# A change to a kernel

A Trainium2 kernel in Tile for eight cores. Each change is traced through the code before it is run; then its result is given, and at the end why.

## The inputs

From the reference program:

~~~python
D_MODEL = 1024
BATCH = 1
SEQ = 512
DEPTH = 2
CHUNK = 64
EPS = 1e-6
NEG_INF = -1e30
N_BRANCH = 3
BR_WIDTH = 512
SGU_BLOCK = 128
SGU_GROUPS = 8
SGU_GROUP_DIM = BR_WIDTH // SGU_GROUPS
MLA_HEADS = 8
MLA_NOPE = 64
MLA_ROPE = 32
MLA_V = 64
MLA_QK = MLA_NOPE + MLA_ROPE
MLA_Q_RANK = 256
MLA_KV_RANK = 128
ROPE_BASE = 10000.0
Q_BLOCK = 128
CA_HEADS = 8
CA_HEAD_DIM = BR_WIDTH // CA_HEADS
LEFT_CHUNKS = 8
BAND = (LEFT_CHUNKS + 1) * CHUNK
REL_CLIP = 128
IN_WIDTHS = (BR_WIDTH, BR_WIDTH, BR_WIDTH,
             MLA_Q_RANK, MLA_KV_RANK, MLA_ROPE, BR_WIDTH,
             BR_WIDTH, BR_WIDTH, BR_WIDTH, BR_WIDTH,
             N_BRANCH * D_MODEL)
D_IN = sum(IN_WIDTHS)
kernel_name = "hybrid_sgu_mla_chunkattn_streaming"
_drawn_inputs = setup_float32
def setup_float32(seed: int = 0) -> dict:
    key = jax.random.key(0)
    ks = jax.random.split(key, 16)
    f32 = jnp.float32
    L, D = DEPTH, D_MODEL
    nrm = lambda k, shape, s: jax.random.normal(k, shape, f32) * s
    return {
        "x": jax.random.normal(ks[0], (BATCH, SEQ, D), f32),
        "w_in": nrm(ks[1], (L, D, D_IN), D ** -0.5),
        "pre_g": 1.0 + nrm(ks[2], (L, D), 0.1),
        "post_g": 1.0 + nrm(ks[3], (L, D), 0.1),
        "sgu_ln_g": 1.0 + nrm(ks[4], (L, BR_WIDTH), 0.1),
        "sgu_ln_b": nrm(ks[5], (L, BR_WIDTH), 0.02),
        "sgu_w": nrm(ks[6], (L, SGU_GROUPS, SGU_BLOCK, SGU_BLOCK), SGU_BLOCK ** -0.5),
        "sgu_b": 1.0 + nrm(ks[7], (L, SGU_GROUPS, SGU_BLOCK), 0.1),
        "mla_q_norm_g": 1.0 + nrm(ks[8], (L, MLA_Q_RANK), 0.1),
        "mla_kv_norm_g": 1.0 + nrm(ks[9], (L, MLA_KV_RANK), 0.1),
        "mla_w_uq": nrm(ks[10], (L, MLA_Q_RANK, MLA_HEADS * MLA_QK), MLA_Q_RANK ** -0.5),
        "mla_w_ukv": nrm(ks[11], (L, MLA_KV_RANK, MLA_HEADS * (MLA_NOPE + MLA_V)), MLA_KV_RANK ** -0.5),
        "ca_rel_bias": nrm(ks[12], (L, CA_HEADS, 2 * REL_CLIP + 1), 0.5),
        "w_branch": nrm(ks[13], (L, N_BRANCH, BR_WIDTH, D), BR_WIDTH ** -0.5),
        "gate_b": nrm(ks[14], (L, N_BRANCH, D), 0.1),
        "w_out": nrm(ks[15], (L, D, D), D ** -0.5),
    }
def setup_float32(seed=0):
    import zlib
    import numpy as np
    out = dict(_drawn_inputs(seed))
    spreads = {}
    factors = {'sgu_ln_b': 4.672, 'mla_q_norm_g': 4.733, 'mla_kv_norm_g': 2.946}
    for name, (base, spread) in spreads.items():
        noise = np.random.default_rng([zlib.crc32(name.encode()), seed]).standard_normal(out[name].shape)
        drawn = base * np.exp(spread * noise) if base else spread * noise
        out[name] = __import__('jax').numpy.asarray(drawn.astype(out[name].dtype))
    for name, factor in factors.items():
        out[name] = (out[name] * factor).astype(out[name].dtype)
    return out
def setup_inputs():
    return {k: jnp.asarray(v).astype(jnp.bfloat16) for k, v in setup_float32(0).items()}
~~~

## The kernel

This version passes the check below.

~~~python
import numpy as np
import concourse.bass as bass
from concourse import mybir
BF = mybir.dt.bfloat16
F32 = mybir.dt.float32
H16 = mybir.dt.float16
AF = mybir.ActivationFunctionType
ALU = mybir.AluOpType
AX = mybir.AxisListType
W = ("core_a", "core_b", "hbm")
G = [list(range(8))]
EPS = 1e-6
DEPTH = 4
L = 2
OFF = dict(u=0, v=512, za=1024, lat=1536, zb=1952, q=2464, k=2976, vc=3488, zc=4000, g=4512)
def input_shard_spec():
    return {
        "x": (None, W, None),
        "sgu_w": (None, W, None, None),
        "sgu_b": (None, W, None),
        "sgu_ln_g": (None, W),
        "sgu_ln_b": (None, W),
        "mla_w_uq": (None, None, W),
        "mla_w_ukv": (None, None, W),
        "ca_rel_bias": (None, W, None),
    }
def _consts():
    import ml_dtypes
    bf = ml_dtypes.bfloat16
    eye = np.eye(128, dtype=np.float32)
    anti = eye[::-1].copy()
    mask = np.zeros((128, 128), np.float32)
    mask[:64, 64:] = -1e30
    cb = np.concatenate([eye, anti, mask], axis=1).astype(bf)
    i = np.arange(128)
    pair = (i[:, None] % 64 == i[None, :] % 64).astype(np.float32)
    inv = (np.float32(10000.0) ** (-np.arange(16, dtype=np.float32) / np.float32(16))).astype(np.float32)
    ang = (np.arange(512, dtype=np.float32)[:, None] * inv[None, :]).astype(np.float32)
    cos, sin = np.cos(ang), np.sin(ang)
    tok = np.concatenate([cos, cos, -sin, sin], axis=1).astype(np.float32)
    ch = (np.concatenate([cos.T, cos.T, -sin.T, sin.T], axis=0) * 96 ** -0.5).astype(np.float32)
    return cb, pair, tok, ch
def kernel(tc, ins, outs):
    nc = tc.nc
    cb_np, pair_np, tok_np, ch_np = _consts()
    cb_d = nc.inline_tensor(cb_np, name="cst_bf")
    pair_d = nc.inline_tensor(pair_np, name="cst_pair")
    tok_d = nc.inline_tensor(tok_np, name="cst_tok")
    ch_d = nc.inline_tensor(ch_np, name="cst_ch")
    sp = nc.sync
    act = nc.scalar
    dve = nc.vector
    pool_e = nc.gpsimd
    pe = nc.tensor
    pid = nc.sync.partition_id()
    import contextlib
    with contextlib.ExitStack() as st:
        st.enter_context(nc.allow_non_contiguous_dma(reason="small strided parameter loads"))
        P = st.enter_context(tc.sbuf_pool(name="persist", bufs=1))
        Wk = st.enter_context(tc.sbuf_pool(name="work", bufs=2))
        W3 = st.enter_context(tc.sbuf_pool(name="work3", bufs=3))
        W1 = st.enter_context(tc.sbuf_pool(name="work1", bufs=1))
        ps_big = st.enter_context(tc.psum_pool(name="ps_big", bufs=2))
        ps_pv = st.enter_context(tc.psum_pool(name="ps_pv", bufs=1))
        ps_s = st.enter_context(tc.psum_pool(name="ps_s", bufs=2))
        ps_pt = st.enter_context(tc.psum_pool(name="ps_pt", bufs=2))
        ps_o = st.enter_context(tc.psum_pool(name="ps_o", bufs=1))
        st.enter_context(tc.manual_schedule(engines={mybir.EngineType.PE, mybir.EngineType.DVE, mybir.EngineType.Activation, mybir.EngineType.Pool, mybir.EngineType.SP}))
        def T(shape, dt, name):
            return P.tile(shape, dt, name=name)
        def big(name, dt=F32, shape=(128, 512)):
            return ps_big.tile(list(shape), dt, name=name, tag="big")
        wz = T([128, 128], BF, "wz")
        dve.memset(wz[:], 0.0)
        x0 = T([128, 512], BF, "x0")
        cb = T([128, 384], BF, "cb")
        pgr = T([16, 128], BF, "pgr")
        pair = T([128, 128], F32, "pair")
        for h in range(2):
            sp.dma_start(out=x0[h * 64:(h + 1) * 64, :], in_=ins["x"][0, :, h * 512:(h + 1) * 512])
        act.dma_start(out=cb[:], in_=cb_d[:, :])
        act.dma_start(out=pgr[:], in_=ins["pre_g"].rearrange("l (k p) -> (l k) p", p=128))
        act.dma_start(out=pair[:], in_=pair_d[:, :])
        warm_act = T([128, 1], F32, "warm_act")
        act.activation(warm_act[:], wz[:, 0:1], AF.Exp)
        ident, anti, mask = cb[:, 0:128], cb[:, 128:256], cb[:, 256:384]
        ones = T([64, 128], BF, "ones")
        dve.memset(ones[:], 1.0)
        mhalf = T([128, 8], F32, "mhalf")
        dve.memset(mhalf[:], -0.5)
        invn = T([128, 1], F32, "invn")
        dve.memset(invn[0:64, :], 1.0 / 256)
        dve.memset(invn[64:128, :], 1.0 / 128)
        def warm(t, n, cols=512):
            for _ in range(n):
                pe.matmul(t[:, 0:cols], wz[:], wz[:].unsqueeze(1).to_broadcast((128, cols // 128, 128)), start=True, stop=True)
        lat0 = big("lat")
        warm(lat0, 6)
        preg = T([128, L, 8], BF, "preg")
        ident16 = T([128, 128], H16, "ident16")
        w = ins["w_in"]
        wlat, whead, wg, wbr, wout = {}, {}, {}, {}, {}
        par = {}
        chain = []
        hold = []
        def ld(out, in_):
            x = sp.dma_start(out=out, in_=in_)
            while hold:
                tc.add_manual_dep(x.ins, hold.pop().ins.name, mybir.DependencyInfo(mybir.DependencyClass.Sync, mybir.DependencyReason.DATA), reason="weights behind an exchange")
            if len(chain) >= DEPTH:
                tc.add_manual_dep(x.ins, chain[-DEPTH].ins.name, mybir.DependencyInfo(mybir.DependencyClass.Sync, mybir.DependencyReason.DATA), reason="weight queue depth")
            chain.append(x)
            return x
        def load_lat(l):
            wlat[l] = T([128, 8, 416], BF, f"wlat{l}")
            src = w[l, :, OFF["lat"]:OFF["lat"] + 416].rearrange("(k p) c -> p k c", p=128)
            for k in (0, 2, 4, 6):
                ld(wlat[l][:, k:k + 2, :], src[:, k:k + 2, :])
        def load_head(l, names):
            if l not in whead:
                whead[l] = T([128, 8, 512], BF, f"whead{l}")
            for nm in names:
                i = ["q", "k", "u", "za", "zb", "zc", "v", "vc"].index(nm)
                ld(whead[l][:, :, i * 64:(i + 1) * 64],
                   w[l, :, bass.ds(pid * 64 + OFF[nm], 64)].rearrange("(k p) c -> p k c", p=128))
        def load_gate(l):
            wg[l] = T([128, 8, 384], BF, f"wg{l}")
            for k in (0, 2, 4, 6):
                ld(wg[l][:, k:k + 2, :], w[l, k * 128:(k + 2) * 128, bass.ds(pid * 384 + OFF["g"], 384)].rearrange("(k p) c -> p k c", p=128))
        def load_br(l, n):
            wbr[l, n] = T([128, 4, 1024], BF, f"wbr{l}_{n}")
            src = ins["w_branch"][l, n].rearrange("(R i1 i0) d -> i1 R i0 d", R=8, i1=4)
            for i1 in range(4):
                ld(wbr[l, n][:, i1, :], src[i1])
        def load_out(l):
            wout[l] = W1.tile([128, 8, 1024], BF, name="wout")
            for k in range(8):
                ld(wout[l][:, k, :], ins["w_out"][l, k * 128:(k + 1) * 128, :])
        def sm(name, shape, src, dt=BF):
            t = T(shape, dt, name)
            sp.dma_start(out=t[:], in_=src)
            return t
        load_head(0, ["q", "k"])
        tokcs = T([128, 64], F32, "tokcs")
        sp.dma_start(out=tokcs[64:128, :], in_=tok_d[bass.ds(pid * 64, 64), :])
        scr = nc.dram_tensor("relx", [L, 512], BF)
        rel = ins["ca_rel_bias"]
        sp.dma_start(out=scr[:, 0:257], in_=rel[:, 0, :])
        sp.dma_start(out=scr[:, 257:512].unsqueeze(2), in_=rel[:, 0, 256:257].unsqueeze(2).to_broadcast((L, 255, 1)))
        rc_a = sm("relc", [128, L], rel[:, 0, 256:257].rearrange("l o -> o l").to_broadcast((128, L)))
        qng = sm("qng", [128, L, 2], ins["mla_q_norm_g"].rearrange("l (k p) -> p l k", p=128))
        kvg = sm("kvg", [128, L], ins["mla_kv_norm_g"].rearrange("l p -> p l"))
        H_a = T([128, L, 2, 128], BF, "hank")
        wuq_a = T([128, L, 2, 128], BF, "wuq")
        wukv_a = T([128, L, 128], BF, "wukv")
        ws_a = T([128, L, 128], BF, "ws")
        chcs = T([128, 512], F32, "chcs")
        lnb_a = T([128, L, 64], BF, "lnb")
        sgb_a = T([64, L, 128], BF, "sgb")
        lng_a = T([64, L], BF, "lng")
        gb_a = T([128, L, 3], BF, "gb")
        pg_a = T([128, L, 512], BF, "postg")
        gbf = ins["gate_b"].rearrange("l n d -> l (n d)")
        def load_hank(l):
            sp.dma_start(out=H_a[:, l, :, :], in_=bass.AP(tensor=scr[:, :].tensor, offset=1 + 512 * l, ap=[[1, 128], [128, 2], [1, 128]]))
        def load_up(l):
            sp.dma_start(out=wuq_a[:, l, :, 0:96], in_=ins["mla_w_uq"][l].rearrange("(k p) c -> p k c", p=128))
            sp.dma_start(out=wukv_a[:, l, :], in_=ins["mla_w_ukv"][l])
        def load_ws(l):
            sp.dma_start(out=ws_a[:, l, :], in_=ins["sgu_w"][l, 0])
        def load_post(l):
            for h in range(2):
                sp.dma_start(out=pg_a[h * 64:(h + 1) * 64, l, :], in_=ins["post_g"][l:l + 1, h * 512:(h + 1) * 512].to_broadcast((64, 512)))
        def load_after(l):
            if l == 0:
                load_head(0, ["vc", "v"])
                load_hank(0)
                load_lat(0)
                load_head(0, ["u", "za"])
                load_up(0)
                sp.dma_start(out=chcs[64:128, :], in_=ch_d[:, :])
                load_head(0, ["zb", "zc"])
                load_ws(0)
                sp.dma_start(out=lnb_a[:], in_=ins["sgu_ln_b"][:, :].unsqueeze(0).to_broadcast((128, L, 64)))
                sp.dma_start(out=sgb_a[:], in_=ins["sgu_b"].rearrange("l o t -> o l t").to_broadcast((64, L, 128)))
                sp.dma_start(out=lng_a[:], in_=ins["sgu_ln_g"].rearrange("l c -> c l"))
                for i in range(L):
                    sp.dma_start(out=gb_a[:, i, :], in_=gbf[i, bass.ds(pid * 384, 384)].rearrange("(m p) -> p m", p=128))
                load_gate(0)
                load_br(0, 0)
                load_br(0, 2)
                load_hank(1)
                load_ws(1)
                load_br(0, 1)
                load_post(0)
                load_out(0)
            else:
                load_head(1, ["u", "za"])
                load_up(1)
                load_head(1, ["zb", "zc"])
                load_gate(1)
                load_br(1, 0)
                load_br(1, 2)
                load_post(1)
                load_br(1, 1)
                load_out(1)
        def prep(l):
            d = par[l]
            pt = ps_pt.tile([128, 512], BF, name="pt_ws", tag="pt")
            pe.transpose(pt[:, 0:128], ws_a[:, l], ident)
            wsT = T([128, 128], BF, f"wsT{l}")
            d["wsT"] = wsT
            dve.tensor_copy(wsT[:], pt[:, 0:128])
            pool_e.affine_select(out=wsT[:], in_=wsT[:], pattern=[[1, 128]], compare_op=ALU.is_ge, fill=0.0, base=0, channel_multiplier=-1)
            lngf = T([64, 1], F32, f"lngf{l}")
            pool_e.tensor_copy(lngf[:], lng_a[:, l:l + 1])
            d["lng"] = lngf
        def prep_g(l):
            d = par[l]
            gbh = T([128, 3], F32, f"gbh{l}")
            d["gbh"] = gbh
            pool_e.tensor_scalar(gbh[:], gb_a[:, l], 0.5, None, op0=ALU.mult)
        def prep_up(l):
            d = par[l]
            wuq = wuq_a[:, l]
            pool_e.tensor_copy(wuq[:, :, 96:112], wuq[:, :, 80:96])
            pool_e.tensor_copy(wuq[:, :, 112:128], wuq[:, :, 64:80])
            d["wuq"], d["wukv"] = wuq, wukv_a[:, l]
        def prep2(l):
            d = par[l]
            pw = ps_pt.tile([128, 512], F32, name="pw", tag="pt")
            pe.matmul(pw[0:64, 0:128], lnb_a[:, l], d["wsT"][:], start=True, stop=True)
            B2 = T([64, 128], F32, f"B2{l}")
            dve.tensor_tensor(B2[:], pw[0:64, 0:128], sgb_a[:, l], op=ALU.add)
            d["B2"] = B2
        def prep_lat(l):
            lg = T([128, 4], F32, f"lg{l}")
            dve.memset(lg[:], 1.0)
            dve.tensor_copy(lg[:, 0:1], qng[:, l, 0:1])
            dve.tensor_copy(lg[:, 2:3], qng[:, l, 1:2])
            dve.tensor_copy(lg[:, 1:2], kvg[:, l:l + 1])
            return lg
        def prep_bias(l):
            pb = ps_pt.tile([128, 512], F32, name="pb_rel", tag="pt")
            for i in range(2):
                pe.matmul(pb[:, i * 128:(i + 1) * 128], H_a[:, l, i, :], anti, start=True, stop=True)
            bias = T([128, 512], BF, f"bias{l}")
            rcf = T([128, 1], F32, f"rcf{l}")
            dve.tensor_copy(rcf[:], rc_a[:, l:l + 1])
            dve.memset(bias[:, 0:256], 0.0)
            dve.tensor_scalar(bias[:, 0:256], bias[:, 0:256], rcf[:], None, op0=ALU.add)
            dve.tensor_copy(bias[:, 256:384], pb[:, 128:256])
            dve.tensor_tensor(bias[:, 384:512], pb[:, 0:128], mask, op=ALU.add)
            return bias
        def rms_small(ss_ap, name):
            tot = ps_s.tile([128, 512], F32, name=f"tot_{name}", tag="s")
            pe.matmul(tot[:, 0:1], pair[:], ss_ap, start=True, stop=True)
            a = Wk.tile([128, 1], F32, name="rms_a")
            dve.tensor_scalar(a[:], tot[:, 0:1], 1.0 / 1024, EPS, op0=ALU.mult, op1=ALU.add)
            r = Wk.tile([128, 1], F32, name="rms_r")
            pool_e.tensor_tensor(r[:], a[:], mhalf[:, 0:1], op=ALU.pow)
            return r
        class Fill:
            def __init__(self):
                self.q = []
            def add(self, fn):
                self.q.append(fn)
            def __call__(self, n):
                for _ in range(min(n, len(self.q))):
                    self.q.pop(0)()
        lgs, biases = {}, {}
        def layer_body(l, x_h, x_b, lat):
            H = H16
            xr = [W1.tile([128, 8, 4, 64], BF, name=f"xr{h}", tag=f"xr{h}") for h in range(2)]
            xs = W1.tile([128, 8, 512], H, name="xs", tag="xs")
            xrep = T([128, 8, 64], BF, f"xrep{l}")
            latT = T([128, 8, 3, 64], H, f"latT{l}")
            kT = T([128, 512], H, f"kT{l}")
            krr = T([128, 512], H, f"krr{l}")
            vsr = T([128, 8, 8], F32, f"vsr{l}")
            gr = T([128, 8, 3, 64], H, f"gr{l}")
            yr = [T([128, 4, 64], BF, f"yr{l}_{n}") for n in range(3)]
            outs_ = [xr[0][:], xr[1][:], xrep[:], latT[:], krr[64:128, :], vsr[:], gr[:]] + [y[:] for y in yr]
            with tc.collective(replica_groups=G, shared_outs=outs_, sems=11) as cc:
                sems = list(cc.sems)
                def send(pairs, **kw):
                    s = sems.pop(0)
                    m = 0
                    for (dst, src), pat in pairs:
                        m += cc.remote_dma_broadcast_einops(dst, src, remote_sem=s, **pat)
                    return lambda: cc.wait_inc(s, m, acquire=[dst for (dst, _), _ in pairs])
                return layer_in(l, x_h, x_b, lat, send, xr, xs, xrep, latT, kT, krr, vsr, gr, yr)
        def layer_in(l, x_h, x_b, lat, send, xr, xs, xrep, latT, kT, krr, vsr, gr, yr):
            H = H16
            xT = [T([128, 4, 64], BF, f"xT{l}_{h}") for h in range(2)]
            pT = ps_pt.tile([128, 4, 128], BF, name="pT_x", tag="pt")
            for j in range(4):
                pe.transpose(pT[:, j, :], x_b[:, j * 128:(j + 1) * 128], ident)
            ss = Wk.tile([128, 1], F32, name="ss")
            junk = W1.tile([128, 512], BF, name="junk")
            act.activation(junk[:], x_b[:], AF.Square, accum_out=ss[:])
            if l == 0:
                pg_ps = ps_s.tile([128, 512], F32, name="pg_ps", tag="s")
                pe.matmul(pg_ps[:, 0:16], pgr[:], ident[0:16, 0:16], start=True, stop=True)
                dve.tensor_copy(preg[:].rearrange("p l k -> p (l k)"), pg_ps[:, 0:16])
            def cols(h):
                dve.tensor_tensor(xT[h][:], pT[:, :, h * 64:(h + 1) * 64],
                                  preg[:, l, h * 4:(h + 1) * 4].unsqueeze(2).to_broadcast((128, 4, 64)), op=ALU.mult)
            cols(0)
            w0 = send([((xr[0][:], xT[0][:]), dict(repeat="R p k t -> S p R k t"))])
            r = rms_small(ss[:], f"x{l}")
            cols(1)
            warm(lat, 4)
            if l > 0:
                x_h = x_h()
            else:
                dve.tensor_copy(ident16[:], ident)
            dgr = Wk.tile([64, 64], BF, name="dgr")
            dve.tensor_scalar(dgr[:], ident[0:64, 0:64], r[0:64], None, op0=ALU.mult)
            prp = ps_s.tile([128, 512], F32, name="prp", tag="s")
            pe.matmul(prp[:, 0:64], ones[:], dgr[:], start=True, stop=True)
            rown = T([128, 64], BF, f"rown{l}")
            hold.append(act.copy(rown[:], prp[:, 0:64]))
            load_after(l)
            xn = W1.tile([128, 512], H, name="xn")
            dve.tensor_scalar(xn[:], x_h[:], r[:], None, op0=ALU.mult)
            w2 = send([((xrep[:], rown[:]), dict(repeat="R p t -> S p R t"))])
            w1 = send([((xr[1][:], xT[1][:]), dict(repeat="R p k t -> S p R k t"))])
            w0()
            w2()
            w1()
            warm(lat, 1)
            xTn = T([128, 8, 64], H, f"xTn{l}")
            pTn = ps_pt.tile([128, 4, 128], H, name="pT_xn", tag="pt")
            for j in range(4):
                pe.transpose(pTn[:, j, :], xn[:, j * 128:(j + 1) * 128], ident16[:])
            for h in range(2):
                dve.tensor_tensor(xTn[:, h * 4:(h + 1) * 4, :], pTn[:, :, h * 64:(h + 1) * 64],
                                  preg[:, l, h * 4:(h + 1) * 4].unsqueeze(2).to_broadcast((128, 4, 64)), op=ALU.mult)
            def scale(k):
                dve.tensor_tensor(xs[:, k, :].rearrange("p (R t) -> p R t", R=8), xr[k // 4][:, :, k % 4, :], xrep[:], op=ALU.mult)
            lc = {}
            def lat_mm():
                for k in range(8):
                    pe.matmul(lat[0:64, 0:256], xTn[:, k, :], wlat[l][:, k, 0:256], start=(k == 0), stop=(k == 7))
                    pe.matmul(lat[64:128, 0:160], xTn[:, k, :], wlat[l][:, k, 256:416], start=(k == 0), stop=(k == 7))
            def lat_1():
                ssl = Wk.tile([128, 1], F32, name="ssl")
                act.activation(junk[0:64, 0:256], lat[0:64, 0:256], AF.Square, accum_out=ssl[0:64])
                act.activation(junk[64:128, 0:128], lat[64:128, 0:128], AF.Square, accum_out=ssl[64:128])
                latn = lc["n"] = T([128, 256], H, f"latn{l}")
                dve.memset(latn[64:128, 192:256], 0.0)
                t1 = Wk.tile([128, 32], F32, name="t1")
                t2 = Wk.tile([128, 32], F32, name="t2")
                dve.tensor_tensor(t1[64:128, :], lat[64:128, 128:160], tokcs[64:128, 0:32], op=ALU.mult)
                dve.tensor_tensor(t2[64:128, 0:16], lat[64:128, 144:160], tokcs[64:128, 32:48], op=ALU.mult)
                dve.tensor_tensor(t2[64:128, 16:32], lat[64:128, 128:144], tokcs[64:128, 48:64], op=ALU.mult)
                for e in range(2):
                    dve.tensor_tensor(latn[64:128, 128 + 32 * e:160 + 32 * e], t1[64:128, :], t2[64:128, :], op=ALU.add)
                al = Wk.tile([128, 1], F32, name="al")
                dve.tensor_scalar(al[:], ssl[:], invn[:], EPS, op0=ALU.mult, op1=ALU.add)
                rl = lc["r"] = Wk.tile([128, 1], F32, name="rl")
                pool_e.tensor_tensor(rl[:], al[:], mhalf[:, 0:1], op=ALU.pow)
            def lat_2():
                latn, rl = lc["n"], lc["r"]
                dve.tensor_scalar(latn[0:64, :], lat[0:64, 0:256], rl[0:64], None, op0=ALU.mult)
                dve.tensor_scalar(latn[64:128, 0:128], lat[64:128, 0:128], rl[64:128], None, op0=ALU.mult)
            def lat_3():
                lt = T([128, 4, 64], H, f"lt{l}")
                pL = ps_pt.tile([128, 4, 64], H, name="pL", tag="pt")
                for j in range(2):
                    pe.transpose(pL[:, 2 * j:2 * j + 2, :], lc["n"][:, j * 128:(j + 1) * 128], ident16[:])
                dve.tensor_tensor(lt[:], pL[:], lgs[l][:].unsqueeze(2).to_broadcast((128, 4, 64)), op=ALU.mult)
                wl = send([((latT[:], lt[:, 0:3, :]), dict(repeat="R p j t -> S p R j t")),
                           ((krr[64:128, :], lt[0:64, 3, :]), dict(repeat="R p t -> S p (R t)"))])
                wl()
            if l > 0:
                lat_mm()
            pqk = big("pqk")
            warm(pqk, 3)
            for k in range(4):
                scale(k)
            if l > 0:
                lat_1()
            for k in range(4, 8):
                scale(k)
            if l > 0:
                lat_2()
            for k in range(8):
                if k == 7 and l > 0:
                    lat_3()
                pe.matmul(pqk[:], whead[l][:, k, 0:128], xs[:, k, :], start=(k == 0), stop=(k == 7))
            if l == 0:
                lgs[0] = prep_lat(0)
                biases[0] = prep_bias(0)
            qT = W1.tile([64, 512], H, name="qTc")
            kTc = W1.tile([64, 512], H, name="kTc")
            act.mul(qT[:], pqk[0:64, :], 0.125)
            act.copy(kTc[:], pqk[64:128, :])
            pv = ps_pv.tile([128, 4, 128], F32, name="pv", tag="pv")
            for b in range(4):
                for k in range(8):
                    pe.matmul(pv[:, b, :], xs[:, k, b * 128:(b + 1) * 128], whead[l][:, k, 384:512], start=(k == 0), stop=(k == 7))
            vc = W1.tile([128, 4, 64], H, name="vc")
            act.copy(vc[:], pv[:, :, 64:128])
            vsb = W1.tile([128, 4, 64], F32, name="vsb")
            act.copy(vsb[:], pv[:, :, 0:64])
            fill = Fill()
            def group(name, wt, c0, done):
                t = {}
                def one(k):
                    if k == 0:
                        t["t"] = big(name)
                    pe.matmul(t["t"][:], wt[:, k, c0:c0 + 128], xs[:, k, :], start=(k == 0), stop=(k == 7))
                    if k == 7:
                        done(t["t"])
                for k in range(8):
                    fill.add(lambda k=k: one(k))
            th = W1.tile([128, 512], H, name="th", tag="th")
            sza = W1.tile([64, 512], BF, name="sza")
            us = W1.tile([64, 512], BF, name="us")
            def done_uz(t):
                act.activation(th[64:128, :], t[64:128, :], AF.Tanh, scale=0.5)
                dve.scalar_tensor_tensor(sza[:], th[64:128, :], 1.0, t[64:128, :], op0=ALU.add, op1=ALU.mult)
                dve.scalar_tensor_tensor(us[:], t[0:64, :], 0.25, sza[:], op0=ALU.mult, op1=ALU.mult)
            th2 = W1.tile([128, 512], H, name="th2", tag="th2")
            sz = W1.tile([128, 512], BF, name="sz")
            def done_zz(t):
                act.activation(th2[:], t[:], AF.Tanh, scale=0.5)
                dve.scalar_tensor_tensor(sz[:], th2[:], 1.0, t[:], op0=ALU.add, op1=ALU.mult)
            gt = T([128, 3, 512], H, f"gt{l}")
            def done_g(m):
                def f(t):
                    act.activation(gt[:, m, :], t[:], AF.Tanh, scale=0.5, bias=d["gbh"][:, m:m + 1])
                    send([((gr[:, :, m, :], gt[:, m, :]), dict(rearrange="R p (S t) -> S p R t"))])()
                return f
            group("puz", whead[l], 128, done_uz)
            group("pzz", whead[l], 256, done_zz)
            for m in range(3):
                group("pg", wg[l], m * 128, done_g(m))
            ctx = {}
            blk = [0, 1, 2, 3, 3, 2, 1, 0]
            def S(i):
                b = blk[i]
                n = (b + 1) * 128
                s = ps_s.tile([128, 512], F32, name="s", tag="s")
                q_, k_, kd = (qT, kTc, 64) if i < 4 else (ctx["qTm"], kT, 128)
                pe.matmul(s[:, 0:n], q_[0:kd, b * 128:(b + 1) * 128], k_[0:kd, 0:n], start=True, stop=False)
                if i < 4:
                    pe.matmul(s[:, 0:n], ident, biases[l][:, (3 - b) * 128:512], start=False, stop=True)
                else:
                    pe.matmul(s[:, b * 128:n], ident, mask, start=False, stop=True)
                nm = Wk.tile([128, 1], F32, name="nm")
                dve.tensor_reduce(nm[:], s[:, 0:n], axis=AX.X, op=ALU.max, negate=True)
                p = W3.tile([128, 512], H, name="p")
                rs = W3.tile([128, 1], F32, name="rs")
                act.activation(p[:, 0:n], s[:, 0:n], AF.Exp, bias=nm[:], scale=1.0, accum_out=rs[:])
                ctx[i] = [p, rs]
            def D(i):
                p, rs = ctx[i]
                rr = Wk.tile([128, 1], F32, name="rr")
                dve.reciprocal(rr[:], rs[:])
                dg = W3.tile([128, 128], H, name="dg")
                dve.tensor_scalar(dg[:], ident, rr[:], None, op0=ALU.mult)
                ctx[i].append(dg)
            def PT(i):
                b = blk[i]
                n = (b + 1) * 128
                p, rs, dg = ctx[i]
                pt = ps_pt.tile([128, 512], F32, name="pt", tag="pt")
                for j in range(b + 1):
                    pe.matmul(pt[:, j * 128:(j + 1) * 128], p[:, j * 128:(j + 1) * 128], dg[:], start=True, stop=True)
                pT = Wk.tile([128, 512], H, name="pT")
                act.copy(pT[:, 0:n], pt[:, 0:n])
                ctx[i] = pT
            def PV(i):
                b = blk[i]
                if i % 4 == 0:
                    ctx["o"] = ps_o.tile([64, 512], F32, name="o", tag="o")
                o, pT = ctx["o"], ctx[i]
                V = vc if i < 4 else ctx["vm"]
                for j in range(b + 1):
                    pe.matmul(o[:, b * 128:(b + 1) * 128], V[:, j, :], pT[:, j * 128:(j + 1) * 128], start=(j == 0), stop=(j == b))
            def up_q():
                pq = ps_pv.tile([128, 512], F32, name="pq", tag="pv")
                for k, slot in ((0, 0), (1, 2)):
                    pe.matmul(pq[:], d["wuq"][:, k, :], latT[:, :, slot, :], start=(k == 0), stop=(k == 1))
                pk = ps_o.tile([64, 512], F32, name="pk", tag="o")
                pe.matmul(pk[:], d["wukv"][:, 0:64], latT[:, :, 1, :], start=True, stop=True)
                ctx["up"] = pq, pk
            def up_q2():
                pq, pk = ctx["up"]
                qTm = ctx["qTm"] = W1.tile([128, 512], H, name="qTm")
                act.copy(kT[0:64, :], pk[:])
                act.mul(qTm[0:64, :], pq[0:64, :], 96 ** -0.5)
                dve.tensor_tensor(qTm[64:128, :], pq[64:128, :], chcs[64:128, :], op=ALU.mult)
                pool_e.tensor_copy(kT[64:128, :], krr[64:128, :])
            def up_v():
                pvm = ps_pv.tile([128, 4, 128], F32, name="pvm", tag="pv")
                for b in range(4):
                    for e in range(2):
                        pe.matmul(pvm[e * 64:(e + 1) * 64, b, 0:64], latT[:, 2 * b + e, 1, :], d["wukv"][:, 64:128], start=True, stop=True)
                vm = ctx["vm"] = W1.tile([128, 4, 64], H, name="vm")
                act.copy(vm[:], pvm[:, :, 0:64])
            def send_y(n, y):
                send([((yr[n][:], y[:]), dict(rearrange="R (i1 i0) (S t) -> S (R i0) i1 t", sizes=dict(i1=4)))])()
            def stats():
                vst = T([128, 8], F32, f"vst{l}")
                vsq = W1.tile([128, 4, 64], F32, name="vsq", tag="vsq")
                act.activation(vsq[:], vsb[:], AF.Square)
                dve.reduce_sum(vst[:, 0:4], vsb[:], axis=AX.X)
                dve.reduce_sum(vst[:, 4:8], vsq[:], axis=AX.X)
                send([((vsr[:], vst[:]), dict(repeat="R p c -> S p R c"))])()
            def sgu1():
                vs = Wk.tile([128, 8], F32, name="vs")
                dve.reduce_sum(vs[:], vsr[:].rearrange("p R c -> p c R"), axis=AX.X)
                mv = Wk.tile([128, 8], F32, name="mv")
                pool_e.tensor_scalar(mv[:], vs[:], 1.0 / 512, None, op0=ALU.mult)
                m2 = Wk.tile([128, 4], F32, name="m2")
                pool_e.tensor_tensor(m2[:], mv[:, 0:4], mv[:, 0:4], op=ALU.mult)
                va = Wk.tile([128, 4], F32, name="va")
                pool_e.tensor_tensor(va[:], mv[:, 4:8], m2[:], op=ALU.subtract)
                pool_e.tensor_scalar(va[:], va[:], 0.0, EPS, op0=ALU.max, op1=ALU.add)
                vr = Wk.tile([128, 4], F32, name="vr")
                pool_e.tensor_tensor(vr[:], va[:], mhalf[:, 0:4], op=ALU.pow)
                vx = W1.tile([128, 4, 64], F32, name="vx", tag="vsq")
                pool_e.tensor_tensor(vx[:], vsb[:], mv[:, 0:4].unsqueeze(2).to_broadcast((128, 4, 64)), op=ALU.subtract)
                vh = ctx["vh"] = W1.tile([128, 4, 64], BF, name="vh")
                pool_e.tensor_tensor(vh[:], vx[:], vr[:].unsqueeze(2).to_broadcast((128, 4, 64)), op=ALU.mult)
            def sgu3():
                vh = ctx["vh"]
                pm = ps_pv.tile([128, 4, 128], F32, name="pm", tag="pv")
                for b in range(4):
                    pe.matmul(pm[0:64, b, :], vh[:, b, :], d["wsT"][:], start=True, stop=True)
                ya1 = W1.tile([64, 4, 128], BF, name="ya1", tag="ya1")
                dve.scalar_tensor_tensor(ya1[:], pm[0:64], d["lng"][:], d["B2"][:].unsqueeze(1).to_broadcast((64, 4, 128)), op0=ALU.mult, op1=ALU.add)
                y_a = T([64, 512], BF, f"y_a{l}")
                dve.tensor_tensor(y_a[:], ya1[:].rearrange("p b t -> p (b t)"), us[:], op=ALU.mult)
                send_y(0, y_a)
            def y_attn(n, half):
                y = T([64, 512], BF, f"y{n}_{l}")
                x = dve.scalar_tensor_tensor(y[:], ctx["o"][:], 0.25, sz[half * 64:(half + 1) * 64, :], op0=ALU.mult, op1=ALU.mult)
                send_y(n, y)
                if n == 1 and l + 1 < L:
                    hold.append(x)
            pbs = {}
            def branch(n):
                def one(dt):
                    if dt == 0:
                        pbs[n] = big("pb", shape=(128, 8, 64))
                    for i1 in range(4):
                        pe.matmul(pbs[n][:, dt, :], wbr[l, n][:, i1, dt * 128:(dt + 1) * 128], yr[n][:, i1, :], start=(i1 == 0), stop=(i1 == 3))
                for dt in range(8):
                    fill.add(lambda dt=dt: one(dt))
            branch(0)
            branch(2)
            for i in range(8):
                S(i)
                if i == 0:
                    if l == 0:
                        par[0] = {"postg": pg_a[:, 0]}
                    d = par[l]
                    if l == 0:
                        lat_mm()
                        lat_1()
                    else:
                        stats()
                else:
                    D(i - 1)
                if i == 1:
                    if l == 0:
                        stats()
                    prep_up(l)
                if i == 3:
                    up_q()
                    up_q2()
                    sgu1()
                fill(3)
                if i == 0 and l == 0:
                    lat_2()
                if i >= 2:
                    PT(i - 2)
                if i == 2:
                    prep_g(l)
                if i == 4:
                    up_v()
                    if l == 0:
                        prep(0)
                fill(2)
                if i == 0 and l == 0:
                    lat_3()
                if i >= 3:
                    PV(i - 3)
                if i == 5:
                    if l == 0:
                        prep2(0)
                    sgu3()
                if i == 6:
                    y_attn(2, 1)
            D(7)
            PT(6)
            PV(5)
            fill(2)
            PT(7)
            fill(3)
            PV(6)
            fill(2)
            PV(7)
            y_attn(1, 0)
            if l + 1 < L:
                load_lat(l + 1)
                load_head(l + 1, ["q", "k", "vc", "v"])
                par[l + 1] = {"postg": pg_a[:, l + 1]}
                lgs[l + 1] = prep_lat(l + 1)
                prep(l + 1)
                biases[l + 1] = prep_bias(l + 1)
            fill(100)
            if l + 1 < L:
                prep2(l + 1)
            grf = gr[:].rearrange("p R m t -> p (R m t)")
            mn = {}
            for n in (0, 2):
                mn[n] = W1.tile([128, 512], BF, name=f"mn{n}", tag="th2" if n == 0 else "th")
                dve.scalar_tensor_tensor(mn[n][:], grf[:, n * 512:(n + 1) * 512], 1.0, pbs[n][:].rearrange("p a b -> p (a b)"), op0=ALU.add, op1=ALU.mult)
            m01 = W1.tile([128, 512], BF, name="m01", tag="ya1")
            dve.tensor_tensor(m01[:], mn[0][:], mn[2][:], op=ALU.add)
            po = ps_pv.tile([128, 512], F32, name="po", tag="pv")
            warm(po, 4)
            mT = []
            pb1 = [ps_s.tile([128, 4, 64], F32, name="pb1", tag="s") for _ in range(2)]
            for h in range(2):
                for dt in range(4):
                    for i1 in range(4):
                        c = (4 * h + dt) * 128
                        pe.matmul(pb1[h][:, dt, :], wbr[l, 1][:, i1, c:c + 128], yr[1][:, i1, :], start=(i1 == 0), stop=(i1 == 3))
            for h in range(2):
                c = slice(h * 256, (h + 1) * 256)
                mn1 = W1.tile([128, 256], BF, name=f"mn1{h}")
                dve.scalar_tensor_tensor(mn1[:], grf[:, 512 + h * 256:512 + (h + 1) * 256], 1.0, pb1[h][:].rearrange("p a b -> p (a b)"), op0=ALU.add, op1=ALU.mult)
                m = T([128, 4, 64], BF, f"mT{l}_{h}")
                dve.tensor_tensor(m[:].rearrange("p a b -> p (a b)"), m01[:, c], mn1[:], op=ALU.add)
                mT.append(m)
            warm(po, 2)
            for k in range(8):
                for h in range(2):
                    pe.matmul(po[h * 64:(h + 1) * 64, :], mT[k // 4][:, k % 4, :], wout[l][:, k, h * 512:(h + 1) * 512], start=(k == 0), stop=(k == 7))
            lat = big("lat") if l + 1 < L else None
            junk2 = W1.tile([128, 512], BF, name="junk")
            so = Wk.tile([128, 1], F32, name="so")
            act.activation(junk2[:], po[:], AF.Square, accum_out=so[:])
            tg = W1.tile([128, 512], F32, name="tg")
            dve.tensor_tensor(tg[:, 0:256], po[:, 0:256], d["postg"][:, 0:256], op=ALU.mult)
            if lat is not None:
                warm(lat, 2)
            r = rms_small(so[:], f"o{l}")
            dve.tensor_tensor(tg[:, 256:512], po[:, 256:512], d["postg"][:, 256:512], op=ALU.mult)
            if lat is not None:
                warm(lat, 5)
            xb = T([128, 512], BF, f"xb{l}")
            dve.scalar_tensor_tensor(xb[:], tg[:], r[:], x_h[:], op0=ALU.mult, op1=ALU.add)
            if l + 1 == L:
                return None, xb, lat
            def make_xf():
                xf = W1.tile([128, 512], F32, name="xf")
                dve.scalar_tensor_tensor(xf[:], tg[:], r[:], x_h[:], op0=ALU.mult, op1=ALU.add)
                return xf
            return make_xf, xb, lat
        xc, xb, lat = x0, x0, lat0
        for l in range(L):
            xc, xb, lat = layer_body(l, xc, xb, lat)
        fin = W1.tile([128, 8, 512], BF, name="fin", tag="xs")
        with tc.collective(replica_groups=G, shared_outs=[fin[:]], sems=1) as cc:
            (s,) = cc.sems
            n = cc.remote_dma_broadcast_einops(fin[:], xb[:], remote_sem=s, repeat="R p c -> S p R c")
            cc.wait_inc(s, n, acquire=[fin[:]])
        for h in range(2):
            (sp if h == 0 else act).dma_start(
                out=outs[0][0].rearrange("(R t) c -> t R c", R=8)[:, :, h * 512:(h + 1) * 512],
                in_=fin[h * 64:(h + 1) * 64])
~~~

## The check

Each version is built for the chip and then run in the instruction-level simulator with its race detector on. The run must end, and the outputs must be finite and agree with the reference within bounds. A version can fail by a data race, a semaphore race, a deadlock, NaN or inf, wrong values, a read of memory that it has not written, or a refusal by the build. The simulator fills memory that was never written with NaN and refuses most reads of bytes that still belong to an earlier tile. Tile gives a tile its slot at its first write; tiles of one tag take their slots in the order in which the code first writes them, while other ready work may be reordered; a deadlock over slots is found when the kernel is built. The race detector takes semaphore waits and drains, with what follows from them, as order. Queue order serves between TensorE's matmuls and transposes, except in the row-tile case below; on another engine it does not order a compute instruction's write after an earlier compute instruction's read, whatever the distance. It also counts as data races, when nothing orders them, two engines on one PSUM bank and 32-partition quadrant, reads included; two matmuls from different row tiles of one tiling mode into one bank and quadrant; and two Pool instructions in which different Q7 cores both read or both write the same 16 partitions, the cores being counted from each operand's start partition. A wait on an engine's compute instruction covers its earlier compute instructions. Most reads of SBUF or PSUM bytes last written under another tensor's name are refused, padding included.

## Change 1, to the kernel above

~~~diff
--- before.py
+++ after.py
@@ -1,5 +1,6 @@
 import numpy as np
 import concourse.bass as bass
+from concourse.replica_groups import CoreAddress, get_dma_mask_from_physical, logical_to_physical_core_id
 from concourse import mybir
 BF = mybir.dt.bfloat16
 F32 = mybir.dt.float32
@@ -132,9 +133,10 @@
             src = ins["w_branch"][l, n].rearrange("(R i1 i0) d -> i1 R i0 d", R=8, i1=4)
             for i1 in range(4):
                 ld(wbr[l, n][:, i1, :], src[i1])
-        def load_out(l):
-            wout[l] = W1.tile([128, 8, 1024], BF, name="wout")
-            for k in range(8):
+        def load_out(l, k0, k1):
+            if k0 == 0:
+                wout[l] = W1.tile([128, 8, 1024], BF, name="wout")
+            for k in range(k0, k1):
                 ld(wout[l][:, k, :], ins["w_out"][l, k * 128:(k + 1) * 128, :])
         def sm(name, shape, src, dt=BF):
             t = T(shape, dt, name)
@@ -193,7 +195,7 @@
                 load_ws(1)
                 load_br(0, 1)
                 load_post(0)
-                load_out(0)
+                load_out(0, 0, 5)
             else:
                 load_head(1, ["u", "za"])
                 load_up(1)
@@ -203,7 +205,7 @@
                 load_br(1, 2)
                 load_post(1)
                 load_br(1, 1)
-                load_out(1)
+                load_out(1, 0, 8)
         def prep(l):
             d = par[l]
             pt = ps_pt.tile([128, 512], BF, name="pt_ws", tag="pt")
@@ -311,12 +313,12 @@
             r = rms_small(ss[:], f"x{l}")
             cols(1)
             warm(lat, 4)
-            if l > 0:
-                x_h = x_h()
-            else:
+            if l == 0:
                 dve.tensor_copy(ident16[:], ident)
             dgr = Wk.tile([64, 64], BF, name="dgr")
             dve.tensor_scalar(dgr[:], ident[0:64, 0:64], r[0:64], None, op0=ALU.mult)
+            if l > 0:
+                x_h = x_h()
             prp = ps_s.tile([128, 512], F32, name="prp", tag="s")
             pe.matmul(prp[:, 0:64], ones[:], dgr[:], start=True, stop=True)
             rown = T([128, 64], BF, f"rown{l}")
@@ -387,8 +389,6 @@
             if l > 0:
                 lat_2()
             for k in range(8):
-                if k == 7 and l > 0:
-                    lat_3()
                 pe.matmul(pqk[:], whead[l][:, k, 0:128], xs[:, k, :], start=(k == 0), stop=(k == 7))
             if l == 0:
                 lgs[0] = prep_lat(0)
@@ -399,6 +399,8 @@
             act.copy(kTc[:], pqk[64:128, :])
             pv = ps_pv.tile([128, 4, 128], F32, name="pv", tag="pv")
             for b in range(4):
+                if b == 1 and l > 0:
+                    lat_3()
                 for k in range(8):
                     pe.matmul(pv[:, b, :], xs[:, k, b * 128:(b + 1) * 128], whead[l][:, k, 384:512], start=(k == 0), stop=(k == 7))
             vc = W1.tile([128, 4, 64], H, name="vc")
@@ -406,14 +408,15 @@
             vsb = W1.tile([128, 4, 64], F32, name="vsb")
             act.copy(vsb[:], pv[:, :, 0:64])
             fill = Fill()
-            def group(name, wt, c0, done):
+            late = []
+            def group(name, wt, c0, done, last=False):
                 t = {}
                 def one(k):
                     if k == 0:
                         t["t"] = big(name)
                     pe.matmul(t["t"][:], wt[:, k, c0:c0 + 128], xs[:, k, :], start=(k == 0), stop=(k == 7))
                     if k == 7:
-                        done(t["t"])
+                        late.append(lambda: done(t["t"])) if last else done(t["t"])
                 for k in range(8):
                     fill.add(lambda k=k: one(k))
             th = W1.tile([128, 512], H, name="th", tag="th")
@@ -437,7 +440,7 @@
             group("puz", whead[l], 128, done_uz)
             group("pzz", whead[l], 256, done_zz)
             for m in range(3):
-                group("pg", wg[l], m * 128, done_g(m))
+                group("pg", wg[l], m * 128, done_g(m), m == 2)
             ctx = {}
             blk = [0, 1, 2, 3, 3, 2, 1, 0]
             def S(i):
@@ -491,8 +494,8 @@
             def up_q2():
                 pq, pk = ctx["up"]
                 qTm = ctx["qTm"] = W1.tile([128, 512], H, name="qTm")
+                act.mul(qTm[0:64, :], pq[0:64, :], 96 ** -0.5)
                 act.copy(kT[0:64, :], pk[:])
-                act.mul(qTm[0:64, :], pq[0:64, :], 96 ** -0.5)
                 dve.tensor_tensor(qTm[64:128, :], pq[64:128, :], chcs[64:128, :], op=ALU.mult)
                 pool_e.tensor_copy(kT[64:128, :], krr[64:128, :])
             def up_v():
@@ -556,6 +559,8 @@
             branch(2)
             for i in range(8):
                 S(i)
+                if i == 7:
+                    y_attn(2, 1)
                 if i == 0:
                     if l == 0:
                         par[0] = {"postg": pg_a[:, 0]}
@@ -578,6 +583,8 @@
                 fill(3)
                 if i == 0 and l == 0:
                     lat_2()
+                if i == 1 and l == 0:
+                    lat_3()
                 if i >= 2:
                     PT(i - 2)
                 if i == 2:
@@ -587,27 +594,24 @@
                     if l == 0:
                         prep(0)
                 fill(2)
-                if i == 0 and l == 0:
-                    lat_3()
                 if i >= 3:
                     PV(i - 3)
                 if i == 5:
                     if l == 0:
                         prep2(0)
                     sgu3()
-                if i == 6:
-                    y_attn(2, 1)
             D(7)
             PT(6)
+            PT(7)
+            late.pop()()
             PV(5)
-            fill(2)
-            PT(7)
-            fill(3)
+            fill(4)
             PV(6)
-            fill(2)
+            fill(1)
             PV(7)
             y_attn(1, 0)
             if l + 1 < L:
+                load_out(l, 5, 8)
                 load_lat(l + 1)
                 load_head(l + 1, ["q", "k", "vc", "v"])
                 par[l + 1] = {"postg": pg_a[:, l + 1]}
@@ -640,7 +644,6 @@
                 m = T([128, 4, 64], BF, f"mT{l}_{h}")
                 dve.tensor_tensor(m[:].rearrange("p a b -> p (a b)"), m01[:, c], mn1[:], op=ALU.add)
                 mT.append(m)
-            warm(po, 2)
             for k in range(8):
                 for h in range(2):
                     pe.matmul(po[h * 64:(h + 1) * 64, :], mT[k // 4][:, k % 4, :], wout[l][:, k, h * 512:(h + 1) * 512], start=(k == 0), stop=(k == 7))
@@ -671,8 +674,15 @@
         fin = W1.tile([128, 8, 512], BF, name="fin", tag="xs")
         with tc.collective(replica_groups=G, shared_outs=[fin[:]], sems=1) as cc:
             (s,) = cc.sems
-            n = cc.remote_dma_broadcast_einops(fin[:], xb[:], remote_sem=s, repeat="R p c -> S p R c")
-            cc.wait_inc(s, n, acquire=[fin[:]])
+            for arm in tc.SwitchCoreId([mybir.EngineType.Pool], n=512):
+                rank = arm.logical % 8
+                base = arm.logical - rank
+                phys = [logical_to_physical_core_id(base + q, arm.node_id_4) for q in range(8)]
+                to = CoreAddress.from_physical(phys[0])
+                masks = [get_dma_mask_from_physical(p, phys[0]) for p in phys]
+                cc.remote_dma(fin[:, rank, :], xb[:], remote_sem=s, pid=to.pnc, routing_id=arm.pa.rid, dma_engine_mask=masks[rank])
+                if rank == 0:
+                    cc.wait_inc(s, sum(bin(m).count("1") for m in masks), acquire=[fin[:]])
         for h in range(2):
             (sp if h == 0 else act).dma_start(
                 out=outs[0][0].rearrange("(R t) c -> t R c", R=8)[:, :, h * 512:(h + 1) * 512],
~~~

### Trace

1. Hunks in order.
- An import of address and mask helpers.
- `load_out(l, k0, k1)`: the wout slices are split.
- Layer 0 loads 0..5 early and layer 1 loads 0..8.
- `x_h()` moves below `dgr` (tiles xf, tg, rms_r).
- Layer 1 `lat_3` moves from pqk k=7 to pv b=1 (tag pt, latT, one semaphore).
- The third gate group's `done` is deferred through `late` (tag big, gt, gr).
- The order inside `up_q2` is swapped.
- `y_attn(2, 1)` moves to the start of i=7 (tag o).
- Layer 0 `lat_3` moves to i=1.
- The tail order changes: PT(7) now precedes PV(5), and the fills become 4 and 1 (tags pT, pt, big).
- `load_out(l, 5, 8)` is added in the tail.
- `warm(po, 2)` is removed.
- The last exchange becomes a gather onto rank 0 (fin, s).

2. wout. Does every slice have a writer before `wout[l][:, k, ...]` is read? In layer 0, k=0..4 are loaded in `load_after(0)` and k=5,6,7 under `if l + 1 < L`, true for l=0. In layer 1, `load_out(1, 0, 8)` covers all eight. The tile is made only at k0=0, so 5..8 land in the same tile. Layer 1's tile takes the single slot after the layer 0 `po` matmuls, which come earlier in the code. The `hold` entry from `y_attn(1, 0)` attaches to the k=5 load and names a DVE instruction already issued, so it makes no cycle.

3. x_h. `make_xf` reads layer 0's `tg`, `r` and `x_h`. Is that `r` still held? Tag rms_r has two slots: o0 in one, x1 in the other. The next rms_r is o1, far later. `xf` is written before `xn` reads `x_h[:]`. The layer 0 closure still sees x0, because the assignment happens only for l > 0.

4. lat_3, layer 1. It needs `lc["n"]` from `lat_2`, which precedes the pqk loop. pL takes a pt slot; pT_x and pT_xn were read earlier on DVE. Splitting pv between b=0 and b=1 is harmless: b=0's eight matmuls are complete, and pL is another bank. latT is first used in `up_q` at i=3.

5. lat_3, layer 0. It now runs at i=1 after `stats()` and `fill(3)`. `lat_2` ran at i=0. Does `sems.pop(0)` stay consistent? Every core runs the same code, and the sends number w0, w2, w1, stats, latT, three gates and three y, which is 11, matching `sems=11`. The lat0 bank must be free before pzz: fill counts are 5 after i=0 and 8 after i=1's first fill, so pzz starts at the fill(2) of i=1, after `lat_2`'s reads. puz uses pqk's released slot.

6. late. Five groups of eight make 40 fills; the loop gives 8 × (3+2) = 40. The last, at i=7's `fill(2)`, is pg2's k=7, so `late` holds exactly one entry at `late.pop()()`. The lambda holds its own `t`. Then `fill(4)` starts pb0 on dt 0..3, `fill(1)` takes dt 4, and `fill(100)` does the other 11. pb0 takes the slot of pg1, whose tanh came earlier. pb2 takes pg2's slot, whose tanh is already in the Activation queue. yr[0] was received in `sgu3` at i=5, and yr[2] at i=7, before branch 2 begins.

7. y_attn(2, 1). At the start of i=7, which tile is `ctx["o"]`? PV(3) ran at i=6 and PV(4), which makes the new o, runs later in i=7. So o still holds the chunk branch. PV(4)'s first write waits for the DVE read through the single slot. No cycle: the DVE instruction needs only o and sz.

8. The tail. pT has two buffers. PT(5) runs in i=7, then PT(6), then PT(7), with PV(5) only after. The copy of PT(7) is the third live pT and needs PV(5) to finish reading pT(5). Is this a deadlock? On PE: PT(6), PT(7) matmuls, PV(5). PT(7)'s matmuls need PT(5)'s pt bank, released by copy(5). PV(5) needs copy(5), which ran earlier, and the o tile from PV(4). Copy(6) needs pT(4), read by PV(4) in i=7. On Activation, copy(7) waits for PV(5), and PV(5) waits for nothing behind copy(7). The late tanh waits in the Activation queue, but only the Pool send depends on it, and `fill(4)` depends on earlier tiles. There is no cycle; the cost is a stall.

9. dg and p have three buffers. D(7) reuses dg(4), read by PT(4) at i=6; S(7) reuses p(4), likewise. The `up_q2` swap leaves both reads of pq and the kT write intact; `act.mul` and the DVE multiply touch different quadrants of pq (0:64 and 64:128). The removed `warm(po, 2)` carried no wait, and po's first k has `start=(k == 0)`.

10. The last exchange. Previously `repeat="R p c -> S p R c"` sent every core's xb to every core's fin, and every core ran `cc.wait_inc`. Now each arm sends `xb[:]` into `fin[:, rank, :]` at `to = CoreAddress.from_physical(phys[0])`. On rank 0, eight slices 0..7 arrive and the wait is for the sum of the mask bits. Whether each transfer adds exactly its mask's bit count, and what the `rid` field means, lie in code not printed.

11. What of ranks 1 to 7? Who writes their fin? Their arm sends to rank 0 only, nothing else addresses their memory, and `if rank == 0:` gives them no wait. The loop ends, and outside any arm stands `(sp if h == 0 else act).dma_start(out=outs[0][0]..., in_=fin[h * 64:(h + 1) * 64])`, which every core executes.

12. What lies in those bytes? fin has `tag="xs"` in W1, one buffer. xs is 8 × 512 × 2 = 8192 bytes per partition, and fin is the same size. On ranks 1..7 the bytes were last written by layer 1's `scale(k)` as xs in float16. The output DMA reads them under the name fin. The check refuses most reads of bytes last written under another tensor's name, so the read meets that rule on seven cores. Declaring `shared_outs=[fin[:]]` moves no data; whether it re-marks the bytes is not visible.

13. Could it pass? Yes, if only rank 0's memory is checked and its output is the one compared: rank 0's data are complete. The printed check names no such exemption. If the read were let through, the other cores' outputs would be reinterpreted xs values.

14. Weighing. Every reordering in the body closes; the pT order in step 8 only stalls. The masks stay unseen. The one fault on printed lines is the fin read on ranks 1..7, certain on every schedule where those cores are checked. The forecast is a refused read of another tile's data, with a pass as the main alternative.

Verdict before the run: it reads memory that it has not written, or goes out of bounds (chance of passing: 42 in 100).

### Result

The version read memory that it had not written, or went out of bounds.

~~~text
concourse.bass_interp.WorkerFailure: Worker process crashed during simulation: 2 (exit code 1), 3 (exit code 1), 4 (exit code 1), 5 (exit code 1), 6 (exit code 1), 7 (exit code 1), 8 (exit code 1)
Worker 2 raised RuntimeError: Attempt to read data for sbuf tensor fin_1553 (id: 290) accessed memory that's potentially conflicting with
- xs_912 (line 277, id: 170)
(The other workers' errors are in this exception's `raised`, and on stderr.)
~~~

## Trying a fix

Steps 11 and 12 found this fault: workers 2 to 8 are ranks 1 to 7, `fin_1553` is read over `xs_912`, and the line sending only to `phys[0]` set it off. Every core stores the whole output, and the broadcast supplies each with all eight slices.

~~~diff
--- before.py
+++ after.py
@@ -675,13 +675,6 @@
         with tc.collective(replica_groups=G, shared_outs=[fin[:]], sems=1) as cc:
             (s,) = cc.sems
-            for arm in tc.SwitchCoreId([mybir.EngineType.Pool], n=512):
-                rank = arm.logical % 8
-                base = arm.logical - rank
-                phys = [logical_to_physical_core_id(base + q, arm.node_id_4) for q in range(8)]
-                to = CoreAddress.from_physical(phys[0])
-                masks = [get_dma_mask_from_physical(p, phys[0]) for p in phys]
-                cc.remote_dma(fin[:, rank, :], xb[:], remote_sem=s, pid=to.pnc, routing_id=arm.pa.rid, dma_engine_mask=masks[rank])
-                if rank == 0:
-                    cc.wait_inc(s, sum(bin(m).count("1") for m in masks), acquire=[fin[:]])
+            n = cc.remote_dma_broadcast_einops(fin[:], xb[:], remote_sem=s, repeat="R p c -> S p R c")
+            cc.wait_inc(s, n, acquire=[fin[:]])
         for h in range(2):
             (sp if h == 0 else act).dma_start(
~~~

Each core's `fin` gets all eight slices by remote writes, and both output stores wait for the announced count, so no `xs` bytes are read. The form is the one that passed before the change, and `fin` keeps its size and slot. The moved `lat_3`, the deferred gate and the reordered tail stay. Seven workers reached the store, which speaks against a deadlock there; a race or wrong values in those parts could still show. Chance of passing: 87 in 100.

The patched version passed the check.

The run confirms that with all eight slices delivered everywhere the stores read only `fin`, and that the rest of the change passes beside the broadcast; no hunk was tested alone, and the patched version was not run on a chip. It cures the fault but gives up the gather, leaving the new import unused. Confining the stores to rank 0, which would keep the gather, is untried. Worker 2 as rank 1 is likely, not printed.

## Why change 1 failed

The deciding rule is in the printed check and the message: most reads of bytes last written under another tensor's name are refused, this store's read of `fin` among them.

Before the change, `repeat="R p c -> S p R c"` filled every `fin[:, R, :]` slice on every core. That protected the output stores, which stand outside any arm.

A chip would export stale `xs` bytes on those cores (not run). Whether rank 0's gather was complete is not shown, since the run ended before any output was compared.

The trace in hindsight. Steps 11 and 12 decided it: seven cores without a writer, and a shared `xs` slot of 8 × 512 × 2 = 8192 bytes per partition.

False, step 8: on the late tanh, "only the Pool send depends on it". `pb2` also reuses `pg2`'s slot, as step 6 itself says; still no cycle, since branch 2 begins after PV(7).

False, step 11: "gives them no wait". Their arm announces none, but the join pads, so later readers of `fin` wait for the largest arm's total, already supplied there.

The recounted numbers hold: 11 semaphores, 40 fills, 5 + 11 branch steps.

Steps 10 and 12 left mask counts and `shared_outs` to unseen code. The message settles that `shared_outs` does not re-mark the bytes; the patched version no longer uses the masks. The first half of step 13's exemption does not exist, since the memory of the other seven cores is checked. Its second half, that only rank 0's output is compared, stays open: in the patched version every core stores the full result.

To carry over. When an all-to-all push is narrowed to a gather on one core, check every instruction that still reads the destination on the other cores, and who last wrote those bytes under that tile's name.
